# A change to a kernel

A Trainium2 kernel in Tile. Each change is traced through the code before it is run; then its result is given, and at the end why.

## The inputs

From the reference program:

~~~python
D_MODEL = 1024
BATCH = 1
SEQ = 128
DEPTH = 1
DEC_BATCH = 1
DEC_SEQ = 1024
PAST_LEN = 128
GRID_W = 64
N_ATT_HEADS = 8
DIFF_HEAD_DIM = 64
V_HEAD_DIM = 2 * DIFF_HEAD_DIM
QK_WIDTH = N_ATT_HEADS * 2 * DIFF_HEAD_DIM
D_ATT = N_ATT_HEADS * V_HEAD_DIM
D_LRU = 1024
N_LRU_BLOCKS = 8
LRU_BLOCK = D_LRU // N_LRU_BLOCKS
CONV_WIDTH = 4
LRU_C = 8.0
D_MIX = D_ATT + D_LRU
SPLITS = (QK_WIDTH, 2 * QK_WIDTH, 2 * QK_WIDTH + D_ATT, 2 * QK_WIDTH + 2 * D_ATT, 2 * QK_WIDTH + 2 * D_ATT + D_LRU)
D_IN_TOTAL = 2 * QK_WIDTH + 2 * D_ATT + 2 * D_LRU
ROPE_BASE = 10000.0
Q_BLOCK = 128
EPS = 1e-6
kernel_name = "hybrid_diffattn_rglru_prefix_step"
_drawn_inputs = setup_inputs
def setup_inputs(seed: int = 0) -> dict:
    key = jax.random.key(seed)
    ks = jax.random.split(key, 32)
    f32 = jnp.float32
    nrm = lambda k, s, sc: jax.random.normal(k, s, f32) * sc
    a0 = jax.random.uniform(ks[20], (DEPTH, 2, D_LRU), f32, 0.9, 0.999)
    s0 = a0 ** (1.0 / LRU_C)
    return {
        "x_prompt": nrm(ks[0], (BATCH, SEQ, D_MODEL), 1.0),
        "x_sample": nrm(ks[1], (DEC_BATCH, DEC_SEQ, D_MODEL), 1.0),
        "cache_k": nrm(ks[2], (DEC_BATCH, DEPTH, PAST_LEN, N_ATT_HEADS, 2 * DIFF_HEAD_DIM), 1.0),
        "cache_v": nrm(ks[3], (DEC_BATCH, DEPTH, PAST_LEN, N_ATT_HEADS, V_HEAD_DIM), 1.0),
        "state_lru": nrm(ks[4], (DEC_BATCH, DEPTH, 2, D_LRU), 0.5),
        "c": nrm(ks[5], (DEC_BATCH, D_MODEL), 1.0),
        "c_ctx": nrm(ks[6], (D_MODEL,), 1.0),
        "w_ada": nrm(ks[7], (DEPTH, D_MODEL, 3 * D_MODEL), 0.5 * D_MODEL ** -0.5),
        "b_ada": nrm(ks[8], (DEPTH, 3 * D_MODEL), 0.02),
        "g_pre": 1.0 + nrm(ks[9], (DEPTH, D_MODEL), 0.02),
        "w_in": nrm(ks[10], (DEPTH, D_MODEL, D_IN_TOTAL), D_MODEL ** -0.5),
        "lambda_q1": nrm(ks[11], (DEPTH, DIFF_HEAD_DIM), 0.1),
        "lambda_k1": nrm(ks[12], (DEPTH, DIFF_HEAD_DIM), 0.1),
        "lambda_q2": nrm(ks[13], (DEPTH, DIFF_HEAD_DIM), 0.1),
        "lambda_k2": nrm(ks[14], (DEPTH, DIFF_HEAD_DIM), 0.1),
        "g_subln": 1.0 + nrm(ks[15], (DEPTH, V_HEAD_DIM), 0.02),
        "conv_w": nrm(ks[16], (DEPTH, CONV_WIDTH, D_LRU), CONV_WIDTH ** -0.5),
        "conv_b": nrm(ks[17], (DEPTH, D_LRU), 0.02),
        "w_rgate": nrm(ks[18], (DEPTH, 2, N_LRU_BLOCKS, LRU_BLOCK, LRU_BLOCK), LRU_BLOCK ** -0.5),
        "b_rgate": nrm(ks[19], (DEPTH, 2, D_LRU), 0.02),
        "w_igate": nrm(ks[21], (DEPTH, 2, N_LRU_BLOCKS, LRU_BLOCK, LRU_BLOCK), LRU_BLOCK ** -0.5),
        "b_igate": nrm(ks[22], (DEPTH, 2, D_LRU), 0.02),
        "lru_lambda": jnp.log(s0) - jnp.log1p(-s0),
        "w_out": nrm(ks[23], (DEPTH, D_MIX, D_MODEL), D_MIX ** -0.5),
        "g_post": 1.0 + nrm(ks[24], (DEPTH, D_MODEL), 0.02),
    }
def setup_inputs(seed=0):
    import zlib
    import numpy as np
    out = dict(_drawn_inputs(seed))
    spreads = {}
    factors = {'cache_k': 8.0,
     'cache_v': 8.0,
     'state_lru': 3.653,
     'g_pre': 2.991,
     'lambda_q1': 3.533,
     'lambda_k1': 8.0,
     'lambda_q2': 8.0,
     'lambda_k2': 8.0,
     'g_subln': 26.343,
     'b_rgate': 8.0,
     'b_igate': 7.495,
     'g_post': 22.65}
    for name, (base, spread) in spreads.items():
        noise = np.random.default_rng([zlib.crc32(name.encode()), seed]).standard_normal(out[name].shape)
        drawn = base * np.exp(spread * noise) if base else spread * noise
        out[name] = __import__('jax').numpy.asarray(drawn.astype(out[name].dtype))
    for name, factor in factors.items():
        out[name] = (out[name] * factor).astype(out[name].dtype)
    return out
~~~

## The kernel

This version passes the check below. Parts that the changes do not touch are left out, as marked.

~~~python
from contextlib import ExitStack
import numpy as np
import concourse.bass as bass
import concourse.tile as tile
from concourse import mybir
from concourse._compat import with_exitstack
from concourse.masks import make_identity
F32 = mybir.dt.float32
F32R = mybir.dt.float32r
F16 = mybir.dt.float16
I32 = mybir.dt.int32
AF = mybir.ActivationFunctionType
ALU = mybir.AluOpType
AX = mybir.AxisListType
PSUM = bass.MemoryType.PSUM
DRAM = bass.MemoryType.DRAM
P = 128
D = 1024
KT = D // P
NH = 8
HD = 64
CTX = 128
LAT = 1024
T = CTX + LAT
# ... lines 25 to 31 stand in the diff
EPS = 1e-6
# ... lines 33 to 39 stand in the diff
    ("b_igate", 16), ("lru_lambda", 16), ("state_lru", 16), ("g_subln", 1), ("cond", 16),
]
VEC_OFF = {}
_o = 0
for _n, _w in VEC_LAYOUT:
    VEC_OFF[_n] = (_o, _o + _w)
    _o += _w
NVEC = _o
@with_exitstack
def hybrid_step_kernel(ctx: ExitStack, tc: tile.TileContext, io):
    nc = tc.nc
    V, S, G, PE = nc.vector, nc.scalar, nc.gpsimd, nc.tensor
    const = ctx.enter_context(tc.tile_pool(name="const", bufs=1))
    dr = ctx.enter_context(tc.tile_pool(name="dr", bufs=1, space=DRAM))
    def f(ap):
        return ap.bitcast(F32)
    def move(out, in_):
        nc.sync.dma_start(out=f(out), in_=f(in_))
    def split_lo(eng, lo, val, hi):
        eng.tensor_tensor(out=lo, in0=val, in1=f(hi), op=ALU.subtract)
    def mm3(out, lh, ll, rh, rl, start, stop):
        PE.matmul(out, lhsT=lh, rhs=rh, start=start, stop=False)
        PE.matmul(out, lhsT=lh, rhs=rl, start=False, stop=False)
        PE.matmul(out, lhsT=ll, rhs=rh, start=False, stop=stop)
    qs = [dr.tile([P, 3, T], F32R, name=f"qs{h}") for h in range(NH)]
    ks = [dr.tile([P, 2, T], F32R, name=f"ks{h}") for h in range(NH)]
    vs = [dr.tile([P, 9, 2 * P], F32, name=f"vs{i}") for i in range(NH // 2)]
    kcs = dr.tile([P, 2, NH, P], F32R, name="kcs")
    sgs = [dr.tile([P, T], F32, name=f"sgs{h}") for h in range(NH)]
    mix = [dr.tile([P, 2, T], F32R, name=f"mix{i}") for i in range(2 * KT)]
    gate_d = dr.tile([2, D], F32, name="gate_d")
    rst_d = [dr.tile([1, T], F32, name=f"rst{h}") for h in range(NH)]
    vec = const.tile([P, NVEC], F32, name="vec")
    nc.sync.dma_start(out=vec, in_=io["vecs"])
# ... lines 74 to 79 left out
    G.memset(onesf, 1.0)
    ones = const.tile([P, P], F32R, name="ones")
    V.tensor_copy(out=ones, in_=onesf)
    vmx = const.tile([P, NH, 10], F32, name="vmx")
    sgv = const.tile([P, NH], F32, name="sgv")
    epsh = const.tile([P, NH], F32, name="epsh")
    lamv = const.tile([P, 4, HD], F32, name="lamv")
    nc.sync.dma_start(out=lamv, in_=io["lamv"].to_broadcast([P, 4, HD]))
    lprod = const.tile([P, 2, HD], F32, name="lprod")
    V.tensor_tensor(out=lprod, in0=lamv[:, 0::2, :], in1=lamv[:, 1::2, :], op=ALU.mult)
    lsum = const.tile([P, 2], F32, name="lsum")
    V.tensor_reduce(out=lsum, in_=lprod, axis=AX.X, op=ALU.add)
    lexp = const.tile([P, 2], F32, name="lexp")
    S.activation(out=lexp, in_=lsum, func=AF.Exp)
    lam = const.tile([P, 1], F32, name="lam")
    V.tensor_tensor(out=lam, in0=lexp[:, 0:1], in1=lexp[:, 1:2], op=ALU.subtract)
    V.tensor_scalar(out=lam, in0=lam, scalar1=LAM_INIT, scalar2=None, op0=ALU.add)
    nsc = const.tile([P, 1], F32, name="nsc")
    V.tensor_scalar(out=nsc, in0=lam, scalar1=-1.0, scalar2=None, op0=ALU.mult)
    V.tensor_tensor(out=nsc, in0=nsc, in1=lam, op=ALU.max)
    V.tensor_scalar(out=nsc, in0=nsc, scalar1=1.0, scalar2=None, op0=ALU.max)
    V.reciprocal(out=nsc, in_=nsc)
    V.tensor_scalar(out=nsc, in0=nsc, scalar1=SC, scalar2=None, op0=ALU.mult)
    fac = const.tile([P, 2], F32, name="fac")
    V.tensor_copy(out=fac[:, 0:1], in_=nsc)
    V.scalar_tensor_tensor(out=fac[:, 1:2], in0=lam, scalar=-1.0, in1=nsc, op0=ALU.mult, op1=ALU.mult)
    epsk = const.tile([P, 1], F32, name="epsk")
    V.tensor_tensor(out=epsk, in0=nsc, in1=nsc, op=ALU.mult)
    V.tensor_scalar(out=epsk, in0=epsk, scalar1=EPS, scalar2=None, op0=ALU.mult)
    gsub = const.tile([P, 1], F32, name="gsub")
    V.tensor_scalar(out=gsub, in0=vcol("g_subln"), scalar1=1.0 - LAM_INIT, scalar2=None, op0=ALU.mult)
    epsc = const.tile([P, 1], F32, name="epsc")
    G.memset(epsc, EPS)
# ... lines 113 to 117 left out
    with ExitStack() as pa:
        psa = pa.enter_context(tc.tile_pool(name="psa", bufs=1, space=PSUM))
        def big(name):
            return psa.tile([P, 3, 512], F32, tag="big", name=name)
        def small(name):
            return psa.tile([P, 512], F32, tag="small", name=name, bufs=5)
        hp = pa.enter_context(tc.tile_pool(name="hp", bufs=1))
        hTh = [hp.tile([P, T], F32R, name=f"hTh{k}") for k in range(KT)]
        hTl = [hp.tile([P, T], F32R, name=f"hTl{k}") for k in range(KT)]
        wp = pa.enter_context(tc.tile_pool(name="wp", bufs=2))
        def load_w(pair):
            raw = wp.tile([P, 2, KT, P], F32, tag="wraw", name=f"wraw{pair}")
            nc.sync.dma_start(out=raw, in_=io["w_in"][2 * pair:2 * pair + 2].rearrange("m p k c -> p m k c"))
            hi = wp.tile([P, 2, KT, P], F32R, tag="whi", name=f"whi{pair}")
            lo = wp.tile([P, 2, KT, P], F32R, tag="wlo", name=f"wlo{pair}")
            for m in range(2):
                V.tensor_copy(out=hi[:, m], in_=raw[:, m])
                split_lo(G, lo[:, m], raw[:, m], hi[:, m])
            return hi, lo
        def inproj(w, m, name):
            hi, lo = w
            accs = []
            for j in range(NCH):
                acc = small(f"{name}_{j}")
                accs.append(acc[:, :CH])
                for k in range(KT):
                    mm3(acc[:, :CH], hi[:, m, k], lo[:, m, k],
                        hTh[k][:, j * CH:(j + 1) * CH], hTl[k][:, j * CH:(j + 1) * CH],
                        k == 0, k == KT - 1)
            return accs
        with ExitStack() as st:
            sp = st.enter_context(tc.tile_pool(name="sp", bufs=1))
            sw = st.enter_context(tc.tile_pool(name="sw", bufs=2))
            ca, cb = VEC_OFF["cond"]
            sig = sp.tile([P, KT, 2], F32, name="sig")
            S.activation(out=sig, in_=vec[:, ca:cb].rearrange("p (k w) -> p k w", w=2), func=AF.Sigmoid)
# ... lines 154 to 158 left out
            split_lo(V, csl, cs, csh)
            xt = [sp.tile([P, T], F32, name=f"xt{k}") for k in range(KT)]
            for k in range(KT):
                nc.sync.dma_start(out=xt[k], in_=io["xT"][:, k])
            ssq = big("ssq")
            for k in range(KT):
                sq = sw.tile([P, T], F32, tag="sq", name=f"sq{k}", bufs=1)
                S.activation(out=sq, in_=xt[k], func=AF.Square)
# ... lines 167 to 174 left out
            rt = sw.tile([P, T], F32, tag="sq", name="rt", bufs=1)
            S.activation(out=rt.rearrange("p (j c) -> p j c", j=NCH), in_=ssq[:, :, :CH], func=AF.Sqrt,
                         scale=1.0 / D, bias=epsc)
            rb = sp.tile([P, T], F32, name="rb")
            V.reciprocal(out=rb, in_=rt)
            nt = sw.tile([P, T], F32, tag="sq", name="nt", bufs=1)
# ... lines 181 to 188 left out
            def mod_block(col):
                acc = small(f"mod{col}")
# ... lines 191 to 266 left out
        with ExitStack() as lr:
            lp = lr.enter_context(tc.tile_pool(name="lp", bufs=1, reuse_waits="tile"))
# ... lines 269 to 275 left out
            for pr in range(NH // 2):
                wx = load_w(16 + pr)
                wg = load_w(20 + pr)
                for m in range(2):
                    n = 2 * pr + m
                    acc = inproj(wx, m, f"xacc{n}")
# ... lines 282 to 304 left out
                    for d in range(2):
                        for kind, bname in ((0, "b_rgate"), (2, "b_igate")):
# ... lines 307 to 312 left out
                            S.activation(out=gs.rearrange("p (j c) -> p j c", j=3), in_=ga[:, :, :UC], func=AF.Sigmoid,
                                         bias=vec[:, b0:b0 + 1])
                            gates[d, kind] = gs
                    aa, ww = [], []
                    for d in range(2):
                        sidx = 8 * d + n
                        a_ = lp.tile([P, UW], F32, tag="a", name=f"a{n}_{d}", bufs=2)
                        S.activation(out=a_, in_=gates[d, 0], func=AF.Exp, scale=spn[:, sidx:sidx + 1])
                        S.activation(out=gates[d, 0], in_=gates[d, 0], func=AF.Tanh, scale=spp[:, sidx:sidx + 1])
                        w_ = lp.tile([P, UW], F32, tag="w", name=f"w{n}_{d}", bufs=2)
                        V.tensor_tensor(out=w_, in0=a_, in1=a_, op=ALU.mult)
                        V.scalar_tensor_tensor(out=w_, in0=w_, scalar=1.0, in1=gates[d, 0], op0=ALU.add, op1=ALU.mult)
                        i_ = gates[d, 2]
                        G.tensor_tensor(out=i_, in0=i_, in1=u, op=ALU.mult)
                        aa.append(a_)
                        ww.append(w_)
                    for d in range(2):
                        S.activation(out=ww[d], in_=ww[d], func=AF.Sqrt)
                    for d in range(2):
# ... lines 332 to 336 left out
                        c0, c1 = 0, CTX
                        l0, l1 = ULAT, ULAT + LAT
                        step = 1 if d == 0 else -1
                        for b0, b1, init in ((c0, c1, 0.0), (l0, l1, st_)):
                            V.tensor_tensor_scan(out=h_[:, b0:b1][:, ::step], data0=a_[:, b0:b1][:, ::step],
                                                 data1=i_[:, b0:b1][:, ::step], initial=init, op0=ALU.mult, op1=ALU.add)
                        e0 = c1 - 1 if d == 0 else 0
                        V.tensor_copy(out=stout[:, sidx:sidx + 1], in_=h_[:, e0:e0 + 1])
                    hf, hb = ww
                    gacc = inproj(wg, m, f"gacc{n}")
                    sg = lp.tile([P, T], F32, tag="sg", name=f"lsg{n}")
                    for j in range(NCH):
                        c = slice(j * CH, (j + 1) * CH)
                        S.activation(out=sg[:, c], in_=gacc[j], func=AF.Sigmoid)
                        V.tensor_tensor(out=sg[:, c], in0=gacc[j], in1=sg[:, c], op=ALU.mult)
                    mh = lp.tile([P, T], F32R, tag="a", name=f"lmh{n}", bufs=2)
                    ml = lp.tile([P, T], F32R, tag="a", name=f"lml{n}", bufs=2)
                    for a, b, o in ((0, CTX, 0), (CTX, T, ULAT - CTX)):
                        V.tensor_tensor(out=hf[:, a + o:b + o], in0=hf[:, a + o:b + o], in1=hb[:, a + o:b + o], op=ALU.add)
                        V.tensor_tensor(out=sg[:, a:b], in0=sg[:, a:b], in1=hf[:, a + o:b + o], op=ALU.mult)
                    V.tensor_copy(out=mh, in_=sg)
                    split_lo(G, ml, sg, mh)
                    move(out=mix[KT + n][:, 0], in_=mh)
                    move(out=mix[KT + n][:, 1], in_=ml)
            nc.sync.dma_start(out=io["o_state"], in_=stout)
        with ExitStack() as qk:
            qp = qk.enter_context(tc.tile_pool(name="qp", bufs=2, reuse_waits="tile"))
            cosT = qp.tile([P, LAT], F32, name="cosT", bufs=1)
            sinT = qp.tile([P, LAT], F32, name="sinT", bufs=1)
            nc.sync.dma_start(out=cosT, in_=io["rope"][0])
            nc.sync.dma_start(out=sinT, in_=io["rope"][1])
            swap = [(i + 16) % 32 for i in range(32)]
            for pr in range(NH // 2):
                for which in range(2):
                    w = load_w(4 * which + pr)
                    for m in range(2):
                        h = 2 * pr + m
                        acc = inproj(w, m, f"qk{which}_{h}")
                        t_ = qp.tile([P, T], F32, tag="qf", name=f"qf{which}_{h}")
                        for j in range(NCH):
                            S.activation(out=t_[:, j * CH:(j + 1) * CH], in_=acc[j], func=AF.Copy,
                                         scale=1.0 if which else HD ** -0.5)
                        if which == 1:
                            tp = small(f"ktp{h}")
                            PE.transpose(tp[:, :P], t_[:, :CTX], ident)
                            ko = qp.tile([P, P], F32, tag="ko", name=f"ko{h}")
                            S.copy(out=ko, in_=tp[:, :P])
                            nc.sync.dma_start(out=io["o_k"][:, h * P:(h + 1) * P], in_=ko)
                        lat = t_[:, CTX:]
                        rs = qp.tile([P, LAT], F32, tag="rs", name=f"rs{which}_{h}", bufs=1)
# ... lines 387 to 389 left out
                        V.tensor_tensor(out=lat, in0=lat, in1=rs, op=ALU.add)
                        hi = qp.tile([P, T], F32R, tag="qhi", name=f"qhi{which}_{h}")
                        lo = qp.tile([P, T], F32R, tag="qlo", name=f"qlo{which}_{h}")
                        S.copy(out=hi, in_=t_)
                        split_lo(G, lo, t_, hi)
                        if which == 0:
                            for m2 in range(2):
                                for r in (slice(0, 64), slice(64, 128)):
                                    move(out=qs[h][r, m2], in_=hi[64 * m2:64 * m2 + 64])
                            move(out=qs[h][:, 2], in_=lo)
                        else:
                            move(out=ks[h][0:64, 0], in_=hi[0:64])
                            move(out=ks[h][64:128, 0], in_=lo[0:64])
                            move(out=ks[h][0:64, 1], in_=lo[64:128])
                            move(out=ks[h][64:128, 1], in_=hi[64:128])
                w = load_w(8 + pr)
                for t in range(T // P):
                    acc = small(f"v{pr}_{t}")
                    a3 = acc[:, :2 * P].rearrange("p (m c) -> p m c", m=2)
                    for k in range(KT):
                        mm3(a3, hTh[k][:, t * P:(t + 1) * P], hTl[k][:, t * P:(t + 1) * P],
                            w[0][:, :, k], w[1][:, :, k], k == 0, k == KT - 1)
                    vf = qp.tile([P, 2 * P], F32, tag="vf", name=f"vf{pr}_{t}", bufs=3)
                    S.copy(out=vf, in_=acc[:, :2 * P])
                    if t == 0:
                        nc.sync.dma_start(out=io["o_v"][:, 2 * pr * P:(2 * pr + 2) * P], in_=vf)
                    V.tensor_reduce(out=vmx[:, 2 * pr:2 * pr + 2, t], in_=vf.rearrange("p (m c) -> p m c", m=2), axis=AX.X,
                                    op=ALU.max, apply_absolute_value=True)
                    nc.sync.dma_start(out=vs[pr][:, t], in_=vf)
            vm = qp.tile([P, NH], F32, name="vm", bufs=1)
            V.tensor_reduce(out=vm, in_=vmx, axis=AX.X, op=ALU.max)
            tp = small("vmt")
            PE.transpose(tp[0:NH, :P], vm, ident)
            vr = qp.tile([NH, 1], F32, name="vr", bufs=1)
            V.tensor_reduce(out=vr, in_=tp[0:NH, :P], axis=AX.X, op=ALU.max)
            V.tensor_scalar(out=vr, in0=vr, scalar1=2.0 ** -100, scalar2=None, op0=ALU.max)
            V.tensor_scalar(out=vr.bitcast(I32), in0=vr.bitcast(I32), scalar1=0x7F800000, scalar2=None, op0=ALU.bitwise_and)
            V.reciprocal(out=vr, in_=vr)
            vb = qp.tile([NH, P], F32, name="vb", bufs=1)
            V.tensor_scalar(out=vb, in0=onesf[0:NH], scalar1=vr, scalar2=VSC, op0=ALU.mult, op1=ALU.mult)
            tp = small("vmt2")
            PE.transpose(tp[:, 0:NH], vb, ident[0:NH, 0:NH])
            V.tensor_copy(out=sgv, in_=tp[:, 0:NH])
            V.tensor_tensor(out=epsh, in0=sgv, in1=sgv, op=ALU.mult)
            V.tensor_scalar(out=epsh, in0=epsh, scalar1=epsk, scalar2=None, op0=ALU.mult)
        kp = ctx.enter_context(tc.tile_pool(name="kp", bufs=2, side="right", reuse_waits="tile"))
        with tc.tile_pool(name="gp", bufs=2, reuse_waits="tile") as gpool:
            for pr in range(NH // 2):
                w = load_w(12 + pr)
                for m in range(2):
                    h = 2 * pr + m
                    acc = inproj(w, m, f"ga_{h}")
                    sg = gpool.tile([P, T], F32, tag="sg", name=f"sg{h}")
                    for j in range(NCH):
                        c = slice(j * CH, (j + 1) * CH)
                        S.activation(out=sg[:, c], in_=acc[j], func=AF.Sigmoid)
# ... lines 446 to 598 stand in the diff
            dst = io["o_p"] if t == 0 else io["o_s"][(t - 1) * P:t * P]
            nc.sync.dma_start(out=xr, in_=src)
            o_ = acc_o[t]
            sq = tp_.tile([P, D], F32, tag="fsq", name=f"fsq{t}")
            ss = tp_.tile([P, 1], F32, tag="ss", name=f"ss{t}")
            S.activation(out=sq, in_=o_, func=AF.Square, accum_out=ss)
            rt = tp_.tile([P, 1], F32, tag="rt", name=f"frt{t}")
            S.activation(out=rt, in_=ss, func=AF.Sqrt, scale=1.0 / D, bias=epsc)
            r0 = tp_.tile([P, 1], F32, tag="r0", name=f"r0{t}")
            V.reciprocal(out=r0, in_=rt)
            V.tensor_scalar(out=ss, in0=ss, scalar1=1.0 / D, scalar2=EPS, op0=ALU.mult, op1=ALU.add)
            V.tensor_tensor(out=ss, in0=ss, in1=r0, op=ALU.mult)
            V.scalar_tensor_tensor(out=ss, in0=ss, scalar=-0.5, in1=r0, op0=ALU.mult, op1=ALU.mult)
            V.scalar_tensor_tensor(out=r0, in0=ss, scalar=1.5, in1=r0, op0=ALU.add, op1=ALU.mult)
# ... lines 613 to 620 stand in the diff
    inv = (np.float32(10000.0) ** (-np.arange(nf, dtype=np.float32) * np.float32(2.0) / np.float32(half))).astype(np.float32)
    t = np.arange(LAT)
    row = (t // GRID_W).astype(np.float32)
    col = (t % GRID_W).astype(np.float32)
    tab = np.zeros((2, P, LAT), np.float32)
    for p in range(P):
        d = p % HD
        pos = row if d < half else col
        ang = pos * inv[d % nf]
        tab[0, p] = np.cos(ang)
        tab[1, p] = np.sin(ang) * np.float32(-1.0 if (d % half) < nf else 1.0)
    return tab
_OUTS = [("o_p", (CTX, D)), ("o_s", (LAT, D)), ("o_k", (CTX, D)), ("o_v", (CTX, D)), ("o_state", (P, 16))]
def _layouts(inputs):
    a = {k: np.asarray(v) for k, v in inputs.items()}
    fm = lambda v, n: v.reshape(n, P).T
    cond = np.stack([a["c"].reshape(KT, P), a["c_ctx"].reshape(KT, P)], axis=1).reshape(2 * KT, P).T
    parts = {
        "b_ada": fm(a["b_ada"], 24), "g_pre": fm(a["g_pre"], 8), "conv_w": fm(a["conv_w"], 32),
        "conv_b": fm(a["conv_b"], 8), "b_rgate": fm(a["b_rgate"], 16), "b_igate": fm(a["b_igate"], 16),
        "lru_lambda": fm(a["lru_lambda"], 16), "state_lru": fm(a["state_lru"], 16),
        "g_subln": fm(a["g_subln"], 1), "cond": cond,
    }
    xp, xs = a["x_prompt"].reshape(CTX, D), a["x_sample"].reshape(LAT, D)
    xT = np.concatenate([xp, xs], axis=0).T.reshape(KT, P, T).transpose(1, 0, 2)
    out = {
        "vecs": np.concatenate([parts[n] for n, _ in VEC_LAYOUT], axis=1),
        "lamv": np.stack([a["lambda_q1"], a["lambda_k1"], a["lambda_q2"], a["lambda_k2"]], axis=1).reshape(1, 4, HD),
        "rope": _rope_tables(),
        "xT": xT,
        "x_prompt": xp,
        "x_sample": xs,
        "w_ada": a["w_ada"].reshape(D, 3 * D),
        "b_gate": a["b_ada"].reshape(1, 3 * D)[:, 2 * D:],
        "g_post": a["g_post"].reshape(1, D),
        "w_in": a["w_in"].reshape(KT, P, 48, P).transpose(2, 1, 0, 3),
        "cache_kT": a["cache_k"].reshape(CTX, NH, P).transpose(2, 1, 0),
        "cache_v": a["cache_v"].reshape(CTX, D),
        "w_rgate": a["w_rgate"].reshape(2, NH, P, P),
        "w_igate": a["w_igate"].reshape(2, NH, P, P),
        "w_out": a["w_out"].reshape(2 * D, D),
    }
    return {k: np.ascontiguousarray(v) for k, v in out.items()}
def kernel(**inputs):
# ... lines 665 to 669 left out
    arrays, io = {}, {}
    for name, arr in host.items():
        arrays[f"in_{name}_dram"] = arr
        io[name] = nc.dram_tensor(f"in_{name}_dram", arr.shape, mybir.dt.from_np(arr.dtype), kind="ExternalInput").ap()
    for name, shape in _OUTS:
        io[name] = nc.dram_tensor(f"out_{name}_dram", shape, F32, kind="ExternalOutput").ap()
    with _tile.TileContext(nc) as tc:
        hybrid_step_kernel(tc, io)
    r = _run(nc, [arrays], core_ids=[0]).results[0]
    got = {name: r[f"out_{name}_dram"] for name, _ in _OUTS}
    state = np.ascontiguousarray(got["o_state"].T.reshape(1, 1, 2, D))
    return (got["o_p"].reshape(1, CTX, D), got["o_s"].reshape(1, LAT, D),
            got["o_k"].reshape(1, 1, CTX, NH, P), got["o_v"].reshape(1, 1, CTX, NH, P), state)
~~~

## The check

Each version is built for the chip and then run in the instruction-level simulator with its race detector on. The run must end, and the outputs must be finite and agree with the reference within bounds. A version can fail by a data race, a semaphore race, a deadlock, NaN or inf, wrong values, a read of memory that it has not written, or a refusal by the build. The simulator fills memory that was never written with NaN and refuses most reads of bytes that still belong to an earlier tile. Tile gives a tile its slot at its first write; tiles of one tag take their slots in the order in which the code first writes them, while other ready work may be reordered; a deadlock over slots is found when the kernel is built.

## Change 1, to the kernel above

~~~diff
--- before.py
+++ after.py
@@ -25,7 +25,7 @@
 CH = 384
 NCH = T // CH
 KEYS = CTX + LAT
-NQ = LAT // P
+NT = T // P
 UW = 1158
 UC = UW // 3
 ULAT = 130
@@ -33,7 +33,6 @@
 SC = 4096.0
 LAM_INIT = 0.2
 GRID_W = 64
-HP = 480
 VSC = 2.0 ** 14
 VEC_LAYOUT = [
     ("b_ada", 24), ("g_pre", 8), ("conv_w", 32), ("conv_b", 8), ("b_rgate", 16),
@@ -446,153 +445,271 @@
                         V.tensor_tensor(out=sg[:, c], in0=acc[j], in1=sg[:, c], op=ALU.mult)
                     nc.sync.dma_start(out=sgs[h], in_=sg)
     with ExitStack() as pb:
-        psb_stack = ExitStack()
-        psb = psb_stack.enter_context(tc.tile_pool(name="psb", bufs=2, space=PSUM))
+        psb = pb.enter_context(tc.tile_pool(name="psb", bufs=2, space=PSUM))
+        op = pb.enter_context(tc.tile_pool(name="op", bufs=1, reuse_waits="tile"))
+        acc_o = [op.tile([P, D], F32, name=f"acc{t}") for t in range(NT)]
+        pb.enter_context(tc.manual_schedule())
         def big(name):
             return psb.tile([P, 3, 512], F32, tag="big", name=name)
-        def small(name, tag="pv"):
+        def small(name, tag):
             return psb.tile([P, 512], F32, tag=tag, name=name, bufs=1)
-        op = pb.enter_context(tc.tile_pool(name="op", bufs=1, reuse_waits="tile"))
-        acc_o = [op.tile([P, D], F32, name=f"acc{t}") for t in range(T // P)]
-        def out_group(first, kts, last):
-            wts = []
-            for kt in kts:
-                wr = op.tile([P, D], F32, tag="wor", name=f"wor{kt}", bufs=1)
-                nc.sync.dma_start(out=wr, in_=io["w_out"][kt * P:(kt + 1) * P])
-                wh = op.tile([P, D], F32R, tag="woh", name=f"woh{kt}", bufs=4)
-                wl = op.tile([P, D], F32R, tag="wol", name=f"wol{kt}", bufs=4)
-                S.copy(out=wh, in_=wr)
-                split_lo(G, wl, wr, wh)
-                wts.append((wh, wl))
-            for t in range(T // P):
-                lt = op.tile([P, 4, 2, P], F32R, tag="lt", name=f"lt{kts[0]}_{t}", bufs=2)
-                for i, kt in enumerate(kts):
-                    move(out=lt[:, i], in_=mix[kt][:, :, t * P:(t + 1) * P])
-                for half in range(2):
-                    po = small(f"po{kts[0]}_{t}_{half}", "po")
-                    for i in range(len(kts)):
-                        mm3(po, lt[:, i, 0], lt[:, i, 1], wts[i][0][:, half * 512:(half + 1) * 512],
-                            wts[i][1][:, half * 512:(half + 1) * 512], i == 0, i == len(kts) - 1)
-                    dst = acc_o[t][:, half * 512:(half + 1) * 512]
-                    if first:
-                        S.copy(out=dst, in_=po)
-                    else:
-                        V.tensor_tensor(out=dst, in0=dst, in1=po, op=ALU.add)
-                if last:
-                    finish(t)
+        wts = {}
+        def load_wo(kt):
+            wr = op.tile([P, D], F32, tag="wor", name=f"wor{kt}")
+            nc.sync.dma_start(out=wr, in_=io["w_out"][kt * P:(kt + 1) * P])
+            wh = op.tile([P, D], F32R, tag="woh", name=f"woh{kt}", bufs=4)
+            wl = op.tile([P, D], F32R, tag="wol", name=f"wol{kt}", bufs=4)
+            S.copy(out=wh, in_=wr)
+            split_lo(G, wl, wr, wh)
+            wts[kt] = (wh, wl)
+        lts = {}
+        def load_lt(g, t):
+            lt = op.tile([P, 4, 2, P], F32R, tag="lt", name=f"lt{g}_{t}", bufs=2)
+            for i in range(4):
+                move(out=lt[:, i], in_=mix[4 * g + i][:, :, t * P:(t + 1) * P])
+            lts[g, t] = lt
+        def out_mms(po, g, t, half):
+            lt = lts[g, t]
+            c = slice(half * 512, (half + 1) * 512)
+            for i in range(4):
+                wh, wl = wts[4 * g + i]
+                mm3(po, lt[:, i, 0], lt[:, i, 1], wh[:, c], wl[:, c], i == 0, i == 3)
+        def out_evac(po, first, t, half):
+            dst = acc_o[t][:, half * 512:(half + 1) * 512]
+            if first:
+                S.copy(out=dst, in_=po)
+            else:
+                V.tensor_tensor(out=dst, in0=dst, in1=po, op=ALU.add)
+        tiles = [(h, i) for h in range(NH) for i in range(NT)]
+        NTL = len(tiles)
+        kts, vts, qts, ots, st = {}, {}, {}, {}, {}
         with ExitStack() as at:
             kb = at.enter_context(tc.tile_pool(name="kb", bufs=1, reuse_waits="tile"))
-            for h in range(NH):
-                kt_ = kp.tile([P, 2, T + CTX], F32R, tag="kt", name=f"kt{h}")
-                move(out=kt_[:, :, 0:T], in_=ks[h])
-                move(out=kt_[:, :, T:], in_=kcs[:, :, h])
+            def load_k(h):
+                kts[h] = kp.tile([P, 2, T + CTX], F32R, tag="kt", name=f"kt{h}")
+                move(out=kts[h][:, :, 0:T], in_=ks[h])
+                move(out=kts[h][:, :, T:], in_=kcs[:, :, h])
+            def load_v(h):
                 vraw = kb.tile([P, 10, P], F32, tag="vraw", name=f"vraw{h}")
                 nc.sync.dma_start(out=vraw[:, 0:9], in_=vs[h // 2][:, :, (h % 2) * P:(h % 2 + 1) * P])
                 nc.sync.dma_start(out=vraw[:, 9], in_=io["cache_v"][:, h * P:(h + 1) * P])
-                vt = kb.tile([P, 2, 10, P], F16, tag="vt", name=f"vt{h}", bufs=2)
+                vts[h] = (vraw, kb.tile([P, 2, 10, P], F16, tag="vt", name=f"vt{h}", bufs=2))
+            def split_v(h):
+                vraw, vt = vts[h]
                 S.activation(out=vt[:, 0], in_=vraw, func=AF.Copy, scale=sgv[:, h:h + 1])
                 V.scalar_tensor_tensor(out=vt[:, 1], in0=vraw, scalar=sgv[:, h:h + 1], in1=vt[:, 0], op0=ALU.mult,
                                        op1=ALU.subtract)
-                ot = kb.tile([P, T], F32, tag="ot", name=f"ot{h}", bufs=2)
-                for grp in range(5):
-                    if grp == 0:
-                        qw, nq, key0, nk, q0 = CTX, 1, 0, CTX, 0
+            def geom(i):
+                if i == NT - 1:
+                    return 0, CTX, 0
+                return CTX, KEYS, CTX + i * P
+            def load_q(h, i):
+                w = P if i == NT - 1 else 2 * P
+                q0 = geom(i)[2]
+                qt = kp.tile([P, 3, 256], F32R, tag="qt", name=f"qt{h}_{i}")
+                move(out=qt[:, :, :w], in_=qs[h][:, :, q0:q0 + w])
+                for j in range(w // P):
+                    qts[h, i + j] = qt[:, :, j * P:(j + 1) * P]
+            def scores(n, mp):
+                h, i = tiles[n]
+                key0, nk, _ = geom(i)
+                if mp == 0:
+                    st[n] = {"mx": kb.tile([P, 2], F32, tag="mx", name=f"mx{n}", bufs=4),
+                             "sm": kb.tile([P, 2], F32, tag="sm", name=f"sm{n}", bufs=4)}
+                d = st[n]
+                w_ = min(CH, nk)
+                sps = big(f"s{n}_{mp}")
+                rows = slice(64 * mp, 64 * mp + 64)
+                qt, kt_ = qts[h, i], kts[h]
+                for j in range(nk // w_):
+                    c = slice(key0 + j * w_, key0 + (j + 1) * w_)
+                    PE.matmul(sps[:, j, :w_], lhsT=qt[:, mp], rhs=kt_[:, mp, c], start=True, stop=False)
+                    PE.matmul(sps[:, j, :w_], lhsT=qt[rows, 2], rhs=kt_[rows, mp, c], start=False, stop=True)
+                sv = sps[:, :nk // w_, :w_]
+                V.tensor_reduce(out=d["mx"][:, mp:mp + 1], in_=sv, axis=AX.XY, op=ALU.max, negate=True)
+                e_ = kp.tile([P, KEYS], F32, tag=f"e{mp}", name=f"e{n}_{mp}")
+                S.activation(out=e_[:, :nk].rearrange("p (j c) -> p j c", c=w_), in_=sv, func=AF.Exp,
+                             bias=d["mx"][:, mp:mp + 1], accum_out=d["sm"][:, mp:mp + 1])
+                d["e", mp] = e_[:, :nk]
+            def recip(n):
+                d = st[n]
+                d["rc"] = kb.tile([P, 2], F32, tag="rc", name=f"rc{n}", bufs=4)
+                V.reciprocal(out=d["rc"], in_=d["sm"])
+            def combine(n):
+                d = st[n]
+                h, i = tiles[n]
+                nk = geom(i)[1]
+                rc, e0, e1 = d["rc"], d["e", 0], d["e", 1]
+                V.tensor_tensor(out=rc, in0=rc, in1=fac, op=ALU.mult)
+                V.tensor_scalar(out=e0, in0=e0, scalar1=rc[:, 0:1], scalar2=None, op0=ALU.mult)
+                V.scalar_tensor_tensor(out=e1, in0=e1, scalar=rc[:, 1:2], in1=e0, op0=ALU.mult, op1=ALU.add)
+                a16 = kp.tile([P, 2, KEYS], F16, tag="a16", name=f"a16_{n}")
+                S.copy(out=a16[:, 0, :nk], in_=e1)
+                G.tensor_tensor(out=a16[:, 1, :nk], in0=e1, in1=a16[:, 0, :nk], op=ALU.subtract)
+                d["t16"] = kb.tile([P, 2, NT, P], F16, tag="t16", name=f"t16_{n}", bufs=4)
+                d["a16"] = a16
+            def transposes(n, part):
+                d = st[n]
+                nk = geom(tiles[n][1])[1]
+                nc.sync.dma_start_transpose(out=d["t16"][:, part, :nk // P], in_=d["a16"][:, part, :nk])
+            def pv(n):
+                h, i = tiles[n]
+                _, nk, q0 = geom(i)
+                if i == 0:
+                    ots[h] = kb.tile([P, T], F32, tag="ot", name=f"ot{h}", bufs=2)
+                vt, t16 = vts[h][1], st[n]["t16"]
+                acc = small(f"pv{n}", "pv")
+                for j in range(nk // P):
+                    vj = 0 if i == NT - 1 else j + 1
+                    mm3(acc[:, :P], vt[:, 0, vj], vt[:, 1, vj], t16[:, 0, j], t16[:, 1, j], j == 0, j == nk // P - 1)
+                S.copy(out=ots[h][:, q0:q0 + P], in_=acc[:, :P])
+                del st[n]
+            def head_end(h):
+                ot = ots[h]
+                d = {}
+                def squares():
+                    sq = kb.tile([P, T], F32, tag="x1", name=f"osq{h}")
+                    S.activation(out=sq, in_=ot, func=AF.Square)
+                    d["sqs"] = kb.tile([P, 2, T], F32R, tag="y1", name=f"osqs{h}")
+                    V.tensor_copy(out=d["sqs"][:, 0], in_=sq)
+                    split_lo(G, d["sqs"][:, 1], sq, d["sqs"][:, 0])
+                    d["row"] = kb.tile([1, T], F32, tag="x2", name=f"row{h}")
+                def sums(j):
+                    c = slice(j * CH, (j + 1) * CH)
+                    so = small(f"so{h}_{j}", "pv")
+                    for i in range(2):
+                        PE.matmul(so[0:2, :CH], lhsT=ones[:, 0:2], rhs=d["sqs"][:, i, c], start=i == 0, stop=i == 1)
+                    S.copy(out=d["row"][:, c], in_=so[0:1, :CH])
+                    if j == NCH - 1:
+                        d["xc"] = kb.tile([P, NT], F32, tag="xc", name=f"xc{h}")
+                        nc.sync.dma_start(out=d["xc"], in_=d["row"])
+                yi = kb.tile([P, NT], I32, tag="yi", name=f"yi{h}")
+                y_ = kb.tile([P, NT], F32, tag="y_", name=f"y_{h}")
+                tt = kb.tile([P, NT], F32, tag="tt", name=f"tt{h}")
+                def newton(k):
+                    xc = d["xc"]
+                    src = yi.bitcast(F32) if k < 7 else y_
+                    if k == 0:
+                        V.tensor_scalar(out=xc, in0=xc, scalar1=1.0 / P, scalar2=epsh[:, h:h + 1], op0=ALU.mult, op1=ALU.add)
+                    elif k == 1:
+                        V.tensor_scalar(out=yi, in0=xc.bitcast(I32), scalar1=1, scalar2=None, op0=ALU.logical_shift_right)
+                    elif k == 2:
+                        V.tensor_scalar(out=yi, in0=yi, scalar1=-1, scalar2=0x5F3759DF, op0=ALU.mult, op1=ALU.add)
+                    elif k == 3:
+                        V.tensor_scalar(out=xc, in0=xc, scalar1=-0.5, scalar2=None, op0=ALU.mult)
+                    elif k % 3 == 1:
+                        V.tensor_tensor(out=tt, in0=src, in1=src, op=ALU.mult)
+                    elif k % 3 == 2:
+                        V.tensor_tensor(out=tt, in0=tt, in1=xc, op=ALU.mult)
                     else:
-                        qw, nq, key0, nk, q0 = 256, 2, CTX, KEYS, CTX + (grp - 1) * 256
-                    nt_ = nk // P
-                    w_ = min(CH, nk)
-                    qt = kp.tile([P, 3, 256], F32R, tag="qt", name=f"qt{h}_{grp}")
-                    move(out=qt[:, :, :qw], in_=qs[h][:, :, q0:q0 + qw])
-                    t16 = kb.tile([P, 2, 2, 9, P], F16, tag="t16", name=f"t16{h}_{grp}", bufs=2)
-                    for qi in range(nq):
-                        nm = f"{h}_{grp}_{qi}"
-                        qc = slice(qi * P, (qi + 1) * P)
-                        mx = kb.tile([P, 2], F32, tag="mx", name=f"mx{nm}", bufs=4)
-                        sm = kb.tile([P, 2], F32, tag="sm", name=f"sm{nm}", bufs=4)
-                        es = []
-                        with tc.high_priority(offset=HP):
-                            for mp in range(2):
-                                sps = big(f"s{nm}_{mp}")
-                                rows = slice(64 * mp, 64 * mp + 64)
-                                for j in range(nk // w_):
-                                    c = slice(key0 + j * w_, key0 + (j + 1) * w_)
-                                    PE.matmul(sps[:, j, :w_], lhsT=qt[:, mp, qc], rhs=kt_[:, mp, c], start=True, stop=False)
-                                    PE.matmul(sps[:, j, :w_], lhsT=qt[rows, 2, qc], rhs=kt_[rows, mp, c],
-                                              start=False, stop=True)
-                                sv = sps[:, :nk // w_, :w_]
-                                V.tensor_reduce(out=mx[:, mp:mp + 1], in_=sv, axis=AX.XY, op=ALU.max, negate=True)
-                                e_ = kp.tile([P, KEYS], F32, tag=f"e{mp}", name=f"e{nm}_{mp}")
-                                S.activation(out=e_[:, :nk].rearrange("p (j c) -> p j c", c=w_), in_=sv, func=AF.Exp,
-                                             bias=mx[:, mp:mp + 1], accum_out=sm[:, mp:mp + 1])
-                                es.append(e_)
-                        rc = kb.tile([P, 2], F32, tag="rc", name=f"rc{nm}", bufs=4)
-                        V.reciprocal(out=rc, in_=sm)
-                        V.tensor_tensor(out=rc, in0=rc, in1=fac, op=ALU.mult)
-                        e0, e1 = es[0][:, :nk], es[1][:, :nk]
-                        V.tensor_scalar(out=e0, in0=e0, scalar1=rc[:, 0:1], scalar2=None, op0=ALU.mult)
-                        V.scalar_tensor_tensor(out=e1, in0=e1, scalar=rc[:, 1:2], in1=e0, op0=ALU.mult, op1=ALU.add)
-                        a16 = kp.tile([P, 2, KEYS], F16, tag="a16", name=f"a16{nm}")
-                        S.copy(out=a16[:, 0, :nk], in_=e1)
-                        G.tensor_tensor(out=a16[:, 1, :nk], in0=e1, in1=a16[:, 0, :nk], op=ALU.subtract)
-                        for i in range(2):
-                            nc.sync.dma_start_transpose(out=t16[:, qi, i, :nt_], in_=a16[:, i, :nk])
-                    pv = small(f"pv{h}_{grp}")
-                    pv3 = pv[:, :qw].rearrange("p (q c) -> p q c", c=P)
-                    for j in range(nt_):
-                        vj = j + 1 if grp else 0
-                        mm3(pv3, vt[:, 0, vj], vt[:, 1, vj], t16[:, :nq, 0, j], t16[:, :nq, 1, j], j == 0, j == nt_ - 1)
-                    S.copy(out=ot[:, q0:q0 + qw], in_=pv[:, :qw])
-                xc = kb.tile([P, 9], F32, tag="xc", name=f"xc{h}")
-                for j in range(NCH):
-                    c = slice(j * CH, (j + 1) * CH)
-                    sq = kb.tile([P, CH], F32, tag="osq", name=f"osq{h}_{j}", bufs=2)
-                    S.activation(out=sq, in_=ot[:, c], func=AF.Square)
-                    sqs = kb.tile([P, 2, CH], F32R, tag="osqs", name=f"osqs{h}_{j}")
-                    V.tensor_copy(out=sqs[:, 0], in_=sq)
-                    split_lo(G, sqs[:, 1], sq, sqs[:, 0])
-                    so = small(f"so{h}_{j}")
-                    for i in range(2):
-                        PE.matmul(so[0:2, :CH], lhsT=ones[:, 0:2], rhs=sqs[:, i], start=i == 0, stop=i == 1)
-                    row = kb.tile([1, CH], F32, tag="row", name=f"row{h}_{j}", bufs=2)
-                    S.copy(out=row, in_=so[0:1, :CH])
-                    nc.sync.dma_start(out=xc[:, 3 * j:3 * j + 3], in_=row)
-                V.tensor_scalar(out=xc, in0=xc, scalar1=1.0 / P, scalar2=epsh[:, h:h + 1], op0=ALU.mult, op1=ALU.add)
-                yi = kb.tile([P, 9], I32, tag="yi", name=f"yi{h}")
-                V.tensor_scalar(out=yi, in0=xc.bitcast(I32), scalar1=1, scalar2=None, op0=ALU.logical_shift_right)
-                V.tensor_scalar(out=yi, in0=yi, scalar1=-1, scalar2=0x5F3759DF, op0=ALU.mult, op1=ALU.add)
-                V.tensor_scalar(out=xc, in0=xc, scalar1=-0.5, scalar2=None, op0=ALU.mult)
-                y_ = kb.tile([P, 9], F32, tag="y_", name=f"y_{h}")
-                tt = kb.tile([P, 9], F32, tag="tt", name=f"tt{h}")
-                src = yi.bitcast(F32)
-                for _ in range(3):
-                    V.tensor_tensor(out=tt, in0=src, in1=src, op=ALU.mult)
-                    V.tensor_tensor(out=tt, in0=tt, in1=xc, op=ALU.mult)
-                    V.scalar_tensor_tensor(out=y_, in0=tt, scalar=1.5, in1=src, op0=ALU.add, op1=ALU.mult)
-                    src = y_
-                nc.sync.dma_start(out=rst_d[h].rearrange("o (j p i) -> (o p) j i", j=NCH, i=3),
-                                  in_=y_.rearrange("p (j i) -> p j i", i=3))
-                rb = kb.tile([P, T], F32, tag="rb", name=f"rb{h}")
-                nc.sync.dma_start(out=rb, in_=rst_d[h].to_broadcast([P, T]))
-                sg = kb.tile([P, T], F32, tag="sga", name=f"sga{h}")
-                nc.sync.dma_start(out=sg, in_=sgs[h])
-                for j in range(NCH):
-                    c = slice(j * CH, (j + 1) * CH)
-                    V.scalar_tensor_tensor(out=ot[:, c], in0=ot[:, c], scalar=gsub, in1=rb[:, c], op0=ALU.mult, op1=ALU.mult)
-                    G.tensor_tensor(out=ot[:, c], in0=ot[:, c], in1=sg[:, c], op=ALU.mult)
-                    mo = kb.tile([P, 2, CH], F32R, tag="mo", name=f"amo{h}_{j}", bufs=2)
-                    S.copy(out=mo[:, 0], in_=ot[:, c])
-                    split_lo(G, mo[:, 1], ot[:, c], mo[:, 0])
-                    move(out=mix[h][:, :, c], in_=mo)
-            out_group(True, [8, 9, 10, 11], False)
-            out_group(False, [12, 13, 14, 15], False)
-        psb_stack.close()
-        pst = pb.enter_context(tc.tile_pool(name="pst", bufs=6, space=PSUM, reuse_waits="tile"))
-        def small(name, tag):
-            return pst.tile([P, 512], F32, tag="t", name=name)
+                        V.scalar_tensor_tensor(out=y_, in0=tt, scalar=1.5, in1=src, op0=ALU.add, op1=ALU.mult)
+                def spread():
+                    nc.sync.dma_start(out=rst_d[h].rearrange("o (p j) -> (o p) j", j=NT), in_=y_)
+                    d["rb"] = kb.tile([P, T], F32, tag="x1", name=f"rb{h}")
+                    nc.sync.dma_start(out=d["rb"], in_=rst_d[h].to_broadcast([P, T]))
+                    d["sg"] = kb.tile([P, T], F32, tag="x2", name=f"sga{h}")
+                    nc.sync.dma_start(out=d["sg"], in_=sgs[h])
+                def scale():
+                    V.scalar_tensor_tensor(out=ot, in0=ot, scalar=gsub, in1=d["rb"], op0=ALU.mult, op1=ALU.mult)
+                    G.tensor_tensor(out=ot, in0=ot, in1=d["sg"], op=ALU.mult)
+                def store():
+                    mo = kb.tile([P, 2, T], F32R, tag="y1", name=f"amo{h}")
+                    S.copy(out=mo[:, 0], in_=ot)
+                    split_lo(G, mo[:, 1], ot, mo[:, 0])
+                    move(out=mix[h], in_=mo)
+                steps = [(0, squares), (1, lambda: sums(0)), (1, lambda: sums(1)), (2, lambda: sums(2))]
+                steps += [(4 + k // 6, (lambda k=k: newton(k))) for k in range(13)]
+                steps += [(6, spread), (7, scale), (8, store)]
+                return steps
+            units = [(g, t, half) for g in (2, 3, 0) for t in range(NT) for half in range(2)]
+            sched = {}
+            def at_period(n, fn):
+                sched.setdefault(n, []).append(fn)
+            start = {2: 3, 3: 3 + 18 + 4, 0: 3 + 36 + 8}
+            for g in (2, 3, 0):
+                for i in range(4):
+                    at_period(start[g] - 4 + i, (lambda kt=4 * g + i: load_wo(kt)))
+                for t in range(NT):
+                    at_period(start[g] - 2 + 2 * t, (lambda g=g, t=t: load_lt(g, t)))
+            unit_at = {}
+            for g in (2, 3, 0):
+                for u in range(18):
+                    unit_at[start[g] + u] = (g, u // 2, u % 2)
+            LAST = NTL + 3
+            rest = [unit_at.pop(p) for p in sorted(unit_at) if p >= NTL]
+            for n in range(-4, 0):
+                for fn in sched.get(n, []):
+                    fn()
+                if n == -4:
+                    load_k(0)
+                    load_q(0, 0)
+                    load_v(0)
+                if n == -1:
+                    split_v(0)
+            pending = None
+            n = 0
+            while n <= NTL + 12:
+                if n < NTL:
+                    h, i = tiles[n]
+                    if i % 2 == 0 and i < NT - 1:
+                        load_q(h, i + 2)
+                    elif i == NT - 1 and h + 1 < NH:
+                        load_q(h + 1, 0)
+                    if h + 1 < NH:
+                        if i == 1:
+                            load_k(h + 1)
+                        elif i == 2:
+                            load_v(h + 1)
+                        elif i == 6:
+                            split_v(h + 1)
+                    scores(n, 0)
+                if 0 <= n - 3 < NTL:
+                    pv(n - 3)
+                    if tiles[n - 3][1] == NT - 1:
+                        for delay, fn in head_end(tiles[n - 3][0]):
+                            at_period(n + 1 + delay, fn)
+                if 0 <= n - 1 < NTL:
+                    recip(n - 1)
+                if n < NTL:
+                    pass
+                if 0 <= n - 1 < NTL:
+                    combine(n - 1)
+                    transposes(n - 1, 0)
+                    transposes(n - 1, 1)
+                if n < NTL:
+                    scores(n, 1)
+                if pending:
+                    out_evac(*pending)
+                    pending = None
+                if n in unit_at:
+                    g, t, half = unit_at[n]
+                    po = small(f"po{g}_{t}_{half}", "po")
+                    out_mms(po, g, t, half)
+                    pending = (po, g == 2, t, half)
+                for fn in sched.get(n, []):
+                    fn()
+                n += 1
+            if pending:
+                out_evac(*pending)
         tp_ = pb.enter_context(tc.tile_pool(name="tail", bufs=2, reuse_waits="tile"))
         gb = [tp_.tile([P, D], F32, name=f"gb{w}", bufs=1) for w in range(2)]
         for w in range(2):
             nc.sync.dma_start(out=gb[w], in_=gate_d[w:w + 1].to_broadcast([P, D]))
+        for t in sorted({u[1] for u in rest}):
+            if (0, t) not in lts:
+                load_lt(0, t)
+        bank = {"i": 0, "tile": None}
+        def tail_unit(g, t, half):
+            if bank["i"] % 3 == 0:
+                bank["tile"] = big(f"tb{bank['i']}")
+            po = bank["tile"][:, bank["i"] % 3]
+            bank["i"] += 1
+            out_mms(po, g, t, half)
+            out_evac(po, False, t, half)
+        for u in rest:
+            tail_unit(*u)
+        for i in range(4):
+            load_wo(4 + i)
         def finish(t):
             xr = tp_.tile([P, D], F32, tag="xr", name=f"xr{t}", bufs=3)
             src = io["x_prompt"] if t == 0 else io["x_sample"][(t - 1) * P:t * P]
@@ -613,8 +730,13 @@
             V.scalar_tensor_tensor(out=o_, in0=o_, scalar=r0, in1=gb[1 if t == 0 else 0], op0=ALU.mult, op1=ALU.mult)
             V.tensor_tensor(out=xr, in0=xr, in1=o_, op=ALU.add)
             nc.scalar.dma_start(out=dst, in_=xr)
-        out_group(False, [0, 1, 2, 3], False)
-        out_group(False, [4, 5, 6, 7], True)
+        load_lt(1, 0)
+        for t in range(NT):
+            if t + 1 < NT:
+                load_lt(1, t + 1)
+            for half in range(2):
+                tail_unit(1, t, half)
+            finish(t)
 def _rope_tables():
     half = HD // 2
     nf = half // 2
~~~

### Trace

1. Hunks in order.
 - Constants: `NQ` becomes `NT = T // P` = 9; `HP` goes.
 - Pool setup: `psb` now stays open to the end, `op` and the nine `acc` tiles move up, and `tc.manual_schedule()` is entered.
 - `out_group` is split into `load_wo`, `load_lt`, `out_mms` and `out_evac` (tags `wor`, `woh`, `wol`, `lt`, PSUM tag `po`).
 - The head loop becomes per-tile functions over 72 tiles (`kt`, `qt`, `vraw`, `vt`, `e0`, `e1`, `a16`, `t16`, `ot`, PSUM `big` and `pv`).
 - The head's tail becomes `head_end`, a list of (delay, function) steps with tags `x1`, `x2`, `y1`, `xc`, `yi`, `y_`, `tt`. It ends in a write of DRAM tile `mix[h]`.
 - `sched`, `start` and `unit_at` place output work at periods, and one loop issues everything from period 0 up to the tail.
 - Tail: `tail_unit` uses the `big` banks, `finish` is called per tile, and group 1 runs last.

2. PSUM. `big` is [P, 3, 512] fp32, three banks, times 2 slots = 6. `pv` and `po` take one each, so 8 banks in total, which is all the PSUM the Trainium skill gives per partition. The tail's thirds of `big` are each 512 fp32, one bank per matmul. This closes.

3. SBUF in bytes per partition.
 - `op`: 9×4096 + 4096 + 2×16384 + 2×4096 = 81920.
 - `kp`: kt 20480, qt 6144, e0 and e1 18432, a16 9216, together 54272.
 - `kb`: vraw 5120, vt 10240, t16 4×4608 = 18432, ot 9216, x1 4608, y1 9216, x2 4608, together 61440 plus small tiles.
 - The sum is 197632, plus a few KiB of constants. That lies below the roughly 208 KiB (212992 bytes) usable.

4. Tile numbering. `tiles` lists h outermost, i from 0 to 8, so head h holds n = 9h to 9h+8. i = 8 is the context tile: `geom` gives (0, 128, 0). For i = 0, q0 = 128 and for i = 7, q0 = 1024. Together they cover 0 to 1151 of `ot`. `vj` is 0 for the context tile and j+1 otherwise, up to 9, within the ten blocks of `vt`.

5. Do the `qt` loads arrive before use? `load_q(0, 0)` is issued at n = -4 and serves i = 0 and 1. At i = 0 `load_q(h, 2)` is issued, at i = 6 `load_q(h, 8)` with w = 128, and at i = 8 `load_q(h + 1, 0)`. The third load of a pair of slots displaces one last read in the previous period: (h, 4), issued at i = 2, displaces (h, 0), whose last reader is i = 1. No wait points forward. `load_k(h + 1)` at i = 1 displaces the keys of head h-1, last read at 9h-1, which is earlier.

6. Values. `load_v(h + 1)` at i = 2 displaces `vraw{h}`, read by `split_v(h)` at the previous head's i = 6. `split_v(h + 1)` at 9h+6 displaces `vt{h-1}`, last read by `pv` at 9h+2. This is in order.

7. Softmax pipeline. `scores(n, ·)` runs in period n, `recip` and `combine` in n+1, `pv` in n+3. `e0` has two slots; period n+2 displaces tile n, read in n+1. `t16` has four slots: tile n+4 is written in period n+5, while tile n was read in n+3. In period n the `pv(n-3)` reader precedes the `t16` writes, so nothing here waits on a later instruction.

8. `head_end` slots. `pv` of a head's last tile runs at 9h+11, so its steps sit at 9h+12+delay, delays 0 to 8, that is 9h+12 to 9h+20. The next head's `squares` is at 9h+21. `x1` goes from `osq` (delay 0) to `rb` (delay 6), `x2` from `row` to `sga`, `y1` from `osqs` to `amo`. Each older tile is read before the newer is written. `ot` has two slots; head h+2 first writes at 9h+21, after the store at 9h+20. Head 7 stores at 83, inside `while n <= NTL + 12` (84). No cycle appears.

9. Weights and `lt` slots. `start` is {2: 3, 3: 25, 0: 47}. Group 2's weights load in periods -1 to 2 and its units run 3 to 20. Group 3's weights load at 21 to 24, units 25 to 42. Group 0's weights load at 43 to 46, units 47 to 64. `woh` and `wol` with four slots turn over only after the last reader. `lt` for t loads at start-2+2t and is read at start+2t and start+2t+1, displacing t-2, last read at start+2t-3. `rest` is empty, since 64 < 72.

10. Who writes the bytes that `load_lt` moves? It reads `mix[4 * g + i]` for i = 0 to 3. For g = 2 and 3 these are `mix[8]` to `mix[15]`, written by `move(out=mix[KT + n][:, 0], in_=mh)` and its pair in the LRU phase, earlier. For g = 0 they are `mix[0]` to `mix[3]`, written only by `store` in `head_end` among the printed lines: `move(out=mix[h], in_=mo)`.

11. Is head 3 stored before group 0 is loaded? Head 3 holds tiles 27 to 35. `pv(35)` runs at n = 38, and `at_period(n + 1 + delay, fn)` puts `store` (delay 8) at 38+1+8 = 47. The first load is `at_period(start[g] - 2 + 2 * t, ...)` with t = 0: period 45. So `load_lt(0, 0)` is issued two periods before `mix[3]` gets its first write. Heads 0 to 2 store at 20, 29 and 38, which is in time.

12. Could the order inside a period rescue it? 45 is below 47, so it cannot. At period 47 `load_lt(0, 1)` was also appended during setup, before the loop appended `store`, so `for fn in sched.get(n, [])` runs that load first too. From t = 2 (period 49) the loads follow the store.

13. Could dependency tracking reverse it? Dependencies follow traced order: the read comes first, the later store is a write after a read, and the load has no producer to wait for. The body is also under `manual_schedule`. `mix[3]` is a one-slot DRAM tile, untouched by any earlier printed line. The load therefore takes never-written bytes into `lt0_0[:, 3]`, which unit (0, 0, 0) multiplies at period 47.

14. Remaining places: `load_wo(4 + i)` follows group 0's units, group 1 loads after head 7's store at 83, and `finish(t)` follows both halves of its tile. The `rst_d` write and broadcast read are both in `spread`, in that order.

15. Weighing: steps 2 to 9 show no slot cycle and no overflow. Steps 11 to 13 show a read ahead of the only write, on every schedule. Whether reported at build or by the simulator, it should first be met as a read of memory never written; NaN in `acc` would only be its consequence. The forecast is a failure by an unwritten read of `mix[3]`.

Verdict before the run: it reads memory that it has not written, or goes out of bounds (chance of passing: 4 in 100).

### Result

The version produced NaN or inf.

~~~text
NonfiniteError: mix3_92 has 32768 nan elements, 100%
~~~

## Trying a fix

Step 11 found this fault: `mix3_92` is `mix[3]`, and its 32768 NaN elements, 100%, are the 128 × 2 × 128 block of `load_lt(0, 0)` at period 45, before the `store` at 47. The repair must put every group 0 load after that store, hence at 48 or later.

~~~diff
--- before.py
+++ after.py
@@ -626,5 +626,5 @@
             def at_period(n, fn):
                 sched.setdefault(n, []).append(fn)
-            start = {2: 3, 3: 3 + 18 + 4, 0: 3 + 36 + 8}
+            start = {2: 3, 3: 3 + 18 + 4, 0: 3 + 36 + 11}
             for g in (2, 3, 0):
                 for i in range(4):
~~~

With `start[0]` at 50, weights load at 46 to 49, `lt` blocks from 48 and units run 50 to 67, below 72, so `rest` stays empty. A start of 49 would still place the load ahead of `store` within period 47. Slot order and space are unchanged. The remaining risk is a second fault in the new pipeline that the NaN hid, such as a race later on; the printed orders show none. Chance of passing: 84 in 100.

The patched version passed the check.

The pass confirms that starting group 0 at 50, with no other change, clears the fault in the simulator; the patched version was not run on a chip. It cures the order and gives up three periods of group 0's lead, its units now ending at 67. "must put every group 0 load after that store" is too strict: weight loads at 46 and 47 are harmless, and an earlier `store` would serve. The message names no load; `load_lt(0, 1)` has the same count.

## Why change 1 failed

The deciding rule is that dependencies follow the order in which the code issues the accesses: a read issued before its only producer has nothing to wait for. The old kernel was protected because it called `out_group(True, [8, 9, 10, 11], False)` and its second group without the attention heads, and `out_group(False, [0, 1, 2, 3], False)` only after the loop over all heads.

A chip's result would be wrong too: the matmuls would take whatever that DRAM held for token tiles 0 and 1. This is inferred, not run.

The trace in hindsight. Steps 11 and 12 decided the case, and both hold.

The message places the NaN in the DRAM tile itself, which fits the single-tile load of step 13 rather than a later sum in `acc`. Step 15 and the verdict named the right read but the wrong class of failure: they expected a report of an unwritten read, and the check reported that read through its NaN fill, as NaN or inf.

Three steps leaned on unseen matter: step 3's "a few KiB of constants" on left-out lines, step 10 on those lines holding no other writer of `mix[3]`, and step 13 on what `manual_schedule` does. The patched version built and ran to the end with the pools, tags and slot counts unchanged, so steps 2 to 8 dismissed no build refusal or build-time deadlock wrongly. Step 9's turnover for group 0 ran three periods later than it was traced, with `rest` still empty.

To carry over. When a loop is turned into a table of periods, compute for each load the period in which it is issued and the periods of the stores that produce its bytes, and when both fall in one period compare the order in which that period issues them.
